# A change to a kernel

A Trainium2 kernel in raw Bass. Each change is traced through the code before it is run; then its result is given, and at the end why.

## The inputs

From the reference program:

~~~python
D_MODEL = 1024
BATCH = 1
SEQ = 1024
DEPTH = 2
DEC_BATCH = 1
DEC_SEQ = 32
PAST_LEN = 128
CHUNK = 64
N_META = 16
MIX_W = D_MODEL
ATTN_W = MIX_W // 2
LRU_W = MIX_W - ATTN_W
V_DIM = 64
N_HEADS = ATTN_W // V_DIM
QK_NOPE = 64
QK_ROPE = 32
Q_LORA = 768
KV_LORA = 256
LRU_BLOCKS = 8
LRU_BW = LRU_W // LRU_BLOCKS
LRU_C = 8.0
CONV_W = 4
D_FF = 4 * D_MODEL
ROPE_THETA = 10000.0
Q_BLOCK = 128
EPS = 1e-6
SM_SCALE = (QK_NOPE + QK_ROPE) ** -0.5
IN_SPLITS = (Q_LORA, Q_LORA + KV_LORA, Q_LORA + KV_LORA + QK_ROPE, Q_LORA + KV_LORA + QK_ROPE + LRU_W)
IN_W = Q_LORA + KV_LORA + QK_ROPE + 2 * LRU_W
kernel_name = "hybrid_streaming_mla_rglru_step"
_drawn_inputs = setup_inputs
def setup_inputs(seed: int = 0) -> dict:
    key = jax.random.key(seed)
    ks = jax.random.split(key, 27)
    f32 = jnp.float32
    def nrm(k, shape, scale):
        return jax.random.normal(k, shape, f32) * scale
    def gain(k, shape):
        return 1.0 + 0.02 * jax.random.normal(k, shape, f32)
    u = jax.random.uniform(ks[19], (DEPTH, LRU_W), f32, 0.9, 0.999)
    return {
        "x_prompt": nrm(ks[0], (BATCH, SEQ, D_MODEL), 1.0),
        "x_sample": nrm(ks[1], (DEC_BATCH, DEC_SEQ, D_MODEL), 1.0),
        "cache_ckv": nrm(ks[2], (DEPTH, DEC_BATCH, PAST_LEN, KV_LORA), 1.0),
        "cache_kpe": nrm(ks[3], (DEPTH, DEC_BATCH, PAST_LEN, QK_ROPE), 1.0),
        "state_lru_h": nrm(ks[4], (DEPTH, DEC_BATCH, LRU_W), 0.5),
        "state_conv": nrm(ks[5], (DEPTH, DEC_BATCH, CONV_W - 1, LRU_W), 1.0),
        "meta_tokens": nrm(ks[6], (N_META, D_MODEL), 1.0),
        "norm_mix_g": gain(ks[7], (DEPTH, D_MODEL)),
        "w_in": nrm(ks[8], (DEPTH, D_MODEL, IN_W), D_MODEL ** -0.5),
        "q_norm_g": gain(ks[9], (DEPTH, Q_LORA)),
        "w_uq": nrm(ks[10], (DEPTH, Q_LORA, N_HEADS * (QK_NOPE + QK_ROPE)), Q_LORA ** -0.5),
        "kv_norm_g": gain(ks[11], (DEPTH, KV_LORA)),
        "w_ukv": nrm(ks[12], (DEPTH, KV_LORA, N_HEADS * (QK_NOPE + V_DIM)), KV_LORA ** -0.5),
        "conv_w": nrm(ks[13], (DEPTH, CONV_W, LRU_W), CONV_W ** -0.5),
        "conv_b": nrm(ks[14], (DEPTH, LRU_W), 0.02),
        "w_gate_a": nrm(ks[15], (DEPTH, LRU_BLOCKS, LRU_BW, LRU_BW), LRU_BW ** -0.5),
        "b_gate_a": nrm(ks[16], (DEPTH, LRU_W), 0.02),
        "w_gate_x": nrm(ks[17], (DEPTH, LRU_BLOCKS, LRU_BW, LRU_BW), LRU_BW ** -0.5),
        "b_gate_x": nrm(ks[18], (DEPTH, LRU_W), 0.02),
        "lru_lambda": jnp.log(u) - jnp.log1p(-u),
        "attn_out_g": gain(ks[20], (DEPTH, ATTN_W)),
        "lru_out_g": gain(ks[21], (DEPTH, LRU_W)),
        "w_out": nrm(ks[22], (DEPTH, MIX_W, D_MODEL), MIX_W ** -0.5),
        "norm_mlp_g": gain(ks[23], (DEPTH, D_MODEL)),
        "w_up": nrm(ks[24], (DEPTH, D_MODEL, D_FF), D_MODEL ** -0.5),
        "w_down": nrm(ks[25], (DEPTH, D_FF, D_MODEL), D_FF ** -0.5),
        "final_norm_g": gain(ks[26], (D_MODEL,)),
    }
def setup_inputs(seed=0):
    import zlib
    import numpy as np
    out = dict(_drawn_inputs(seed))
    spreads = {}
    factors = {'q_norm_g': 4.24,
     'b_gate_a': 8.0,
     'b_gate_x': 5.473,
     'attn_out_g': 11.875,
     'lru_out_g': 11.527,
     'norm_mlp_g': 2.893,
     'final_norm_g': 7.96}
    for name, (base, spread) in spreads.items():
        noise = np.random.default_rng([zlib.crc32(name.encode()), seed]).standard_normal(out[name].shape)
        drawn = base * np.exp(spread * noise) if base else spread * noise
        out[name] = __import__('jax').numpy.asarray(drawn.astype(out[name].dtype))
    for name, factor in factors.items():
        out[name] = (out[name] * factor).astype(out[name].dtype)
    return out
~~~

## The kernel

This version passes the check below. Parts that the changes do not touch are left out, as marked.

~~~python
from contextlib import ExitStack
import numpy as np
import concourse.bass as bass
from concourse import mybir
F32 = mybir.dt.float32
F32R = mybir.dt.float32r
ALU = mybir.AluOpType
ACT = mybir.ActivationFunctionType
AX_X = mybir.AxisListType.X
P = 128
DM, SEQ, DEPTH, DEC, PAST = 1024, 1024, 2, 32, 128
NMETA, QL, KVL, ROPE, NOPE, NH, LRU, ATT, CW, DFF = 16, 768, 256, 32, 64, 8, 512, 512, 4, 4096
VD = 64
EPS = 1e-6
SM_SCALE = float((NOPE + ROPE) ** -0.5)
STREAM = NMETA + SEQ
TOK = STREAM + DEC
T = TOK + 2
CH = T // 3
KW = 1296
# ... lines 21 to 30 left out
U_SMIX = 0
U_XR, U_GATE, U_GR, U_CKV = [1, 2, 3, 4], [5, 9, 13, 17], [7, 8, 11, 12], [15, 16]
U_KR, U_SKV, U_SQ = 19, 21, 28
U_CQ = [20, 22, 23, 24, 25, 26]
U_UQ = [27, 29, 30, 31, 32, 33]
U_SY, U_V, U_K = 34, 35, 45
U_OY, U_SO, U_OO, U_SMLP, U_MLP = [49, 50, 51, 53, 54, 55, 56, 57], 52, 58, 66, 67
NU = U_MLP + GROUPS * 2 * GT
READ = {U_SMIX: ("root", 1), U_KR: ("kr_ev", 1), U_SKV: ("root", 2), U_SQ: ("root", 3), U_SY: ("root", 4), U_SO: ("root", 5), U_SMLP: ("root", 6)}
for _c in range(4):
    READ[U_XR[_c]] = ("xr_ev", _c + 1)
    READ[U_GR[_c]] = ("gr_ev", _c + 1)
    READ[U_GATE[_c]] = ("gate_r", _c + 1)
    READ[U_GATE[_c] + 1] = ("gate_i", _c + 1)
    READ[U_UQ[_c]] = ("qn_raw", _c + 1) if _c < 2 else ("qn", _c + 1)
    READ[U_K + _c] = ("kf", _c + 1)
for _c in range(2):
    READ[U_CKV[_c]] = ("ckv_ev", _c + 1)
    READ[U_UQ[4 + _c]] = ("qr_ev", _c + 1)
for _c in range(6):
    READ[U_CQ[_c]] = ("cq_ev", _c + 1)
for _c in range(8):
# ... lines 53 to 59 stand in the diff
    LAST_UNIT[B_GR[_c]] = U_GR[_c]
    LAST_UNIT[B_GATE[_c]] = U_GATE[_c] + 1
    LAST_UNIT[B_OO + _c] = U_OO + 2 * _c + 1
for _c in range(2):
    LAST_UNIT[B_CKV[_c]] = U_CKV[_c]
for _c in range(6):
    LAST_UNIT[B_CQ[_c]] = U_CQ[_c]
# ... lines 67 to 70 left out
for _c, _m in enumerate(OY_TILES):
    LAST_UNIT[B_OY + _c] = U_OY[OY_ORDER.index(_m[-1])]
for _c in range(2 * GT * GROUPS):
    LAST_UNIT[B_MLP + _c] = U_MLP + _c
WCOLS = {b: 1024 for b in range(NB)}
for _c in range(4):
    WCOLS[B_GATE[_c]] = 256
for _c in range(6):
    WCOLS[B_UQ + _c] = 768
WCOLS[B_OY + 3] = WCOLS[B_OY + 4] = 512
V_GMIX, V_QG, V_KVG, V_CW, V_CB, V_BA, V_BX, V_LAM, V_AG, V_LG, V_MG, V_GNEXT = 0, 8, 14, 16, 32, 36, 40, 44, 48, 52, 56, 64
NVEC = 72
META_ROWS = NMETA
PAIRS = [(9, META2, META_ROWS, 0, 272, 0), (9, META2, META_ROWS, 272, 384, 0), (9, META2, META_ROWS, 656, 384, 0)]
for _t in range(8):
    _q = NMETA + 128 * _t
    for _lo, _hi in ((0, 272), (272, 656), (656, STREAM)):
        if _hi > _q:
# ... lines 89 to 100 stand in the diff
VTILES = [NMETA + 128 * t for t in range(8)] + [STREAM, META2]
VW = 65 * NH
def o_place(q0):
    if q0 >= STREAM:
        return 5, 272 + q0 - STREAM
# ... lines 106 to 110 left out
FIRST = [min(i for i, x in enumerate(PAIRS) if group(x[3]) == g) for g in range(4)]
LAST = [max(i for i, x in enumerate(PAIRS) if group(x[3]) == g) for g in range(4)]
MAXES = []
for _t in range(7):
# ... lines 115 to 122 left out
    MAXES.append((_b, _r))
MAXES.append(([(0, NMETA + 896, 0, 512), (1, NMETA + 896, 512, 464)], [(0, P, 0, 976, 0, 7)]))
MAXES.append(([(0, NMETA + 896, 784, 256)], [(64, P, 192, 64, 1, 7)]))
MAXES.append(([(0, 0, 0, 256)], [(0, NMETA, 0, NMETA, 0, 8)]))
MAXES.append(([(0, TOK - P, STREAM, 256)], [(96, P, 0, KEY_END - STREAM, 0, 9)]))
def _both(a, b):
# ... lines 129 to 141 stand in the diff
    with ctx:
        enter = ctx.enter_context
        TB, KB = T * 4, KW * 4
        total = 6 * 4096 + 8 * TB + 16 * TB + 8 * TB + 64 + 4 * TB + 2 * KB + KB + 2 * TB + TB
        base = -(-nc.sbuf_base // 32) * 32
        enter(nc.sbuf_tensor("arena", [P, (total + 64) // 4], F32))
# ... lines 148 to 153 left out
        def place(name, region, offset, cols, dt=F32):
            return nc.alloc_sbuf_tensor_at(name, [P, cols], dt, offset=regions[region] + offset, align_bytes=8)
# ... lines 156 to 171 left out
        xch, xcl = tiles("xcs", "X", 6, 2, F32R)
        sqa, sqt = tiles("sqa", "X", 6, 2)
        rs = place("rs", "RS", 0, T)
        cqh, cql = tiles("cqh", "R", 0, 6, F32R), tiles("cql", "R", 8, 6, F32R)
        ckvh = [place("ckvh0", "R", 6 * TB, KW, F32R), place("ckvh1", "R", 14 * TB, KW, F32R)]
        ckvl = [place(f"ckvl{i}", "CK", i * KB, KW, F32R) for i in range(2)]
        qn, qr = tiles("qn", "X", 0, 4), tiles("qr", "X", 4, 2)
# ... lines 179 to 199 stand in the diff
        yh = tiles("yh", "R", 8, 4, F32R)
        yl = tiles("yl", "R", 12, 4, F32R)
        oh, ol = tiles("oh", "X", 4, 4, F32R), tiles("ol", "X", 0, 4, F32R)
        osq = place("osq", "CK", 0, T)
        osqt = place("osqt", "CK", TB, T)
        msq = place("msq", "CS", TB, T)
        xmh, xml = tiles("xmh", "R", 8, 8, F32R), tiles("xml", "R", 0, 8, F32R)
        fh, fl = tiles("fh", "X", 0, 8, F32R), tiles("fl", "G", 0, 8, F32R)
        def sb(name, shape, dt=F32):
            return enter(nc.sbuf_tensor(name, shape, dt))
# ... lines 210 to 224 left out
        ps = enter(nc.psum_tensor("ps", [P, 8, 512], F32))
# ... lines 226 to 230 left out
        S = {}
        for name, per in (
# ... lines 233 to 237 left out
            ("gate_r", 4), ("gate_t", 4), ("gate_i", 4), ("root_t", 4), ("lru_w", 4), ("hid", 4),
            ("gr_ev", 4), ("g_sq", 4), ("g_cube", 4), ("g_tanh", 4), ("y", 4),
            ("ckv_ev", 2), ("ckv_sq", 2), ("ckv_sum", 1), ("ckv_n", 2), ("ckv_hi", 2), ("ckv_lo", 2),
# ... lines 241 to 251 stand in the diff
            ("yout", 8), ("y_st", 0),
        ):
            sem(name, per)
# ... lines 255 to 259 left out
        def slot(u):
            return ps[:, 3 * (u % 2):3 * (u % 2) + 3, 0:CH]
        def half(e):
            return slice(64 * e, 64 * e + 64)
        def wait_alone(engine, name, value):
            value = engine.to_reg(value)
            engine.wait_ge(S["const_in"], 64)
            engine.wait_ge(S[name], value)
# ... lines 268 to 273 stand in the diff
            sp.dma_start(ident[:, :], ident_in[0]).then_inc(S["const_in"], 16)
            sp.dma_start(fg[:, :], fgain).then_inc(S["const_in"], 16)
            for m in range(8):
                sp.dma_start(x[m], xT[m]).then_inc(S[f"x_load{m}"], 16)
            with sp.Fori(0, DEPTH) as L:
                def w(name, k):
                    assert k > 0, name
                    sp.wait_ge(S[name], L * PER[name] + k)
# ... lines 282 to 299 left out
                for h in range(NH):
                    if h in (0, 4):
                        sp.wait_ge(S["qr"], queries_turned[h // 4])
                    if h == 0:
                        sp.wait_ge(S["mm"], y_squares_read)
                    src = qr[h // 4][32 * (h % 4):32 * (h % 4) + 32, :]
                    sp.dma_start(ra[h // 2][PE_ROWS[h % 2], :], src).then_inc(S[f"ra{h // 4}"], 16)
                wait_alone(sp, "w_lo", L * NB + 30)
                sp.dma_start(raw[0][:, :], wst[L * NB + 30]).then_inc(S["raw0"], 16)
                for h in range(NH + 1):
                    if h < NH:
# ... lines 311 to 315 left out
                        if h == 0:
                            sp.wait_ge(S["slot_const"], rows_set)
                        for part, rows in ((0, mth), (1, mtl)):
                            q, m = qs[e][part][:, :].bitcast(F32), rows[:, :].bitcast(F32)
                            sp.dma_start(q[r, NMETA:STREAM].rearrange("a (t n) -> a t n", t=8), m[0:8, :]).then_inc(S["aug"], 16)
                            sp.dma_start(q[r, 0:NMETA], m[8:9, 0:NMETA]).then_inc(S["aug"], 16)
                            sp.dma_start(q[r, STREAM:TOK], m[9:10, P - DEC:P]).then_inc(S["aug"], 16)
                    if h == 6:
                        w("q_lo", 6)
                        for m in (5, 6, 7):
                            sp.dma_start(x[m], x_scr[m]).then_inc(S[f"x_in{m}"], 16)
                    if h == 0:
                        wait_alone(sp, "w_lo", L * NB + 31)
# ... lines 329 to 335 stand in the diff
                            w("sum_out", 16 * (k + 1))
                            flat = sum_scr[2 * j:2 * j + 2, :].rearrange("a (r n) -> (a r) n", r=8)
                            sp.dma_start(comp[:, :], flat).then_inc(S["sum_in"], 16)
                            w("inv", j + 1)
                            sp.dma_start(flat, comp[:, :]).then_inc(S["inv_out"], 16)
                            w("inv_out", 16 * (j + 1))
# ... lines 342 to 353 left out
        def _(pe):
            PASSES = (("h", "h"), ("h", "l"), ("l", "h"))
            with pe.Fori(0, DEPTH) as L:
                def w(name, k):
                    assert k > 0, name
                    pe.wait_ge(S[name], L * PER[name] + k)
# ... lines 360 to 362 left out
                def product(dst, u, b, woff, rhs_h, rhs_l, ready=None):
# ... lines 364 to 366 left out
                    for k in range(n):
                        if ready:
                            ready(k)
                        for i, (a, c) in enumerate(PASSES):
                            wt = (whi if a == "h" else wlo)[b % 2][:, woff + 128 * k:woff + 128 * k + 128]
                            r = (rhs_h if c == "h" else rhs_l)[k]
                            for q in range(3):
                                mm = nc.tensor.matmul(dst(q), wt, r(q), start=(k == 0 and i == 0), stop=(k == n - 1 and i == 2))
                    mm.then_inc(S["mm"], 1)
# ... lines 376 to 379 left out
                def norm_sum(u, tile):
                    take(u)
                    for q in range(3):
                        mm = nc.tensor.matmul(ps[:, 3 * (u % 2) + q, 0:CH], ones[:, :], tile[:, q * CH:(q + 1) * CH], start=True, stop=True)
                    mm.then_inc(S["mm"], 1)
# ... lines 385 to 421 left out
                for t in range(10):
                    u = U_V + t
                    take(u)
                    c0 = VTILES[t]
                    for k in range(2):
                        for i, (a, c) in enumerate((("h", "h"), ("h", "l"), ("l", "h"))):
                            mm = nc.tensor.matmul(ps[:, 3 * (u % 2), :], (ckvh if a == "h" else ckvl)[k][:, c0:c0 + P],
                                                  (whi if c == "h" else wlo)[B_UV % 2][:, 512 * k:512 * k + 512],
                                                  start=(k == 0 and i == 0), stop=(k == 1 and i == 2))
                    mm.then_inc(S["mm"], 1)
# ... lines 432 to 437 left out
                def max_step(h, s):
                    e = h % 2
                    rows = slice(0, MAX_ROWS[e])
# ... lines 441 to 447 left out
                    for bank, q0, k0, n in MAXES[s][0]:
                        mm = nc.tensor.matmul(ps[:, 3 + bank, 0:n], qs[e][0][rows, q0:q0 + P], ks[e][0][rows, k0:k0 + n], start=True, stop=True)
                    mm.then_inc(S["mxmm"], 1)
                def max_rows(h):
                    w("mxc", h + 1)
                    nc.tensor.transpose(ps[:, 3, 0:P], mx[:, :], ident[:, :]).then_inc(S["mxt"], 1)
# ... lines 454 to 459 left out
                for gi in range(NH * NP + LAG):
                    h, i = divmod(gi, NP)
                    e = h % 2
                    if h < NH:
                        rows = slice(0, ALL_ROWS[e])
                        _, k0, _, q0, n, _ = PAIRS[i]
# ... lines 466 to 470 left out
                        for j, (a, c) in enumerate(PASSES):
                            mm = nc.tensor.matmul(ps[:, gi % 3, 0:n], ks[e][0 if a == "h" else 1][rows, k0:k0 + P],
                                                  qs[e][0 if c == "h" else 1][rows, q0:q0 + n], start=(j == 0), stop=(j == 2))
                        mm.then_inc(S["s"], 1)
                    if h + 1 < NH:
                        if i in MX_AT:
                            max_step(h + 1, MX_AT.index(i))
                        if i == MX_END + 1:
                            max_rows(h + 1)
                    if gi >= LAG:
                        gk = gi - LAG
# ... lines 482 to 499 stand in the diff
                    for n, m in enumerate(ms):
                        i = OY_ORDER.index(m)
                        if i == 3:
# ... lines 503 to 516 left out
                with pe.Fori(0, GROUPS) as gg:
                    for k in range(2 * GT):
# ... lines 519 to 526 left out
                        for kk in range(8):
                            if k == GT:
                                pe.wait_ge(S["f_lo"], L * PER["f_lo"] + gg * GT + (kk + 1))
                            for i, (a, c) in enumerate(PASSES):
                                wt = (whi if a == "h" else wlo)[b % 2][:, 128 * kk:128 * kk + 128]
                                for q in range(3):
                                    mm = nc.tensor.matmul(ps[:, 3 * (u % 2) + q, 0:CH], wt, (rh if c == "h" else rl)[kk](q),
                                                          start=(kk == 0 and i == 0), stop=(kk == 7 and i == 2))
                        mm.then_inc(S["mm"], 1)
            pe.wait_ge(S["sq_sum"], DEPTH * 7 + 7)
            pe.wait_ge(S["res_add"], DEPTH * PER["res_add"])
            for q in range(3):
                mm = nc.tensor.matmul(ps[:, q, 0:CH], ones[:, :], msq[:, q * CH:(q + 1) * CH], start=True, stop=True)
            mm.then_inc(S["mm"], 1)
        @block.scalar
        def _(act):
            act.dma_start(vecs[:, :], vec[0]).then_inc(S["const_in"], 16)
            act.wait_ge(S["const_in"], 64)
            for m in range(8):
                act.wait_ge(S[f"x_load{m}"], 16)
                nc.scalar.activation(xgh[m][:, :], x[m], ACT.Copy, scale=col(V_GMIX + m)).then_inc(S["xg_hi"], 1)
# ... lines 548 to 551 left out
            with act.Fori(0, DEPTH) as L:
                def w(name, k):
                    assert k > 0, name
                    act.wait_ge(S[name], L * PER[name] + k)
                def split(b):
# ... lines 557 to 560 left out
                    nc.scalar.activation(whi[b % 2][:, 0:n], raw[b % 2][:, 0:n], ACT.Copy).then_inc(S["w_hi"], 1)
                def root(u, dst, dim):
                    w("mm", u + 1)
                    nc.scalar.activation(chunks(dst), slot(u), ACT.Sqrt, scale=1.0 / dim, bias=eps[:, 0:1]).then_inc(S["root"], 1)
                def xc_hi(c):
# ... lines 566 to 568 left out
                    nc.scalar.activation(xch[:, :], xc[c][:, :], ACT.Copy).then_inc(S["xc_hi"], 1)
# ... lines 570 to 650 left out
                for c in range(6):
                    if c == 1:
                        cq_square(5)
                    nc.scalar.activation(cqh[c][:, :], cq[c][:, :], ACT.Copy, scale=col(V_QG + c)).then_inc(S["cq_hi"], 1)
                split(22)
                w("ckv_full", 1)
                for c in range(2):
                    nc.scalar.activation(ckvh[c][:, :], ckv[c][:, :], ACT.Copy).then_inc(S["ckv_hi"], 1)
                def queries_out(c):
                    w("mm", U_UQ[c] + 1)
                    w("cq_lo", 6)
                    nc.scalar.activation(chunks(qn[c]), slot(U_UQ[c]), ACT.Copy).then_inc(S["qn_raw"], 1)
# ... lines 663 to 668 left out
                for c in range(4):
                    w("y", 4)
                    if c >= 2:
                        w("y_sum", c - 1)
                    nc.scalar.activation((t4[:, 0:T] if c else t3[:, :]), g[c][:, :], ACT.Square).then_inc(S["y_sq"], 1)
                for b in (25, 26, 27):
                    split(b)
                w("qr_ev", 2)
                root(U_SY, rs, LRU)
                split(28)
# ... lines 679 to 687 stand in the diff
                    b0 = 3 * ((U_K + j) % 2)
                    nc.scalar.activation(kf[j][:, :].rearrange("p (c n) -> p c n", c=3), ps[:, b0:b0 + 3, 0:KCH], ACT.Copy).then_inc(S["kf"], 1)
                w("kpe", 16 * 8)
                for e in range(2):
                    nc.scalar.activation(ks[e][0][PE_ROWS[e], :], kpe[PE_ROWS[e], :], ACT.Copy).then_inc(S["kslot_hi"], 1)
                split(29)
                split(30)
                def shift_hi(h):
                    w("mxt", h + 1)
# ... lines 697 to 732 stand in the diff
                    if c == 0:
                        w("y_n", 4)
                    nc.scalar.activation(yh[c][:, :], g[c][:, :], ACT.Copy, scale=col(V_LG + c)).then_inc(S["y_hi"], 1)
# ... lines 736 to 744 left out
                for j in range(4):
                    w("o_n", j + 1)
                    nc.scalar.activation(oh[j][:, :], o[j][:, :], ACT.Copy, scale=col(V_AG + j)).then_inc(S["o_hi"], 1)
# ... lines 748 to 750 left out
                for m in range(8):
# ... lines 752 to 754 left out
                    nc.scalar.activation(xmh[m][:, :], x[m], ACT.Copy, scale=col(V_MG + m)).then_inc(S["xm_hi"], 1)
# ... lines 756 to 761 left out
                def mlp_group(gg, last):
                    for k in range(2 * GT):
                        if not (last and k >= 2 * GT - 2):
                            b = B_MLP + k + 2
                            act.wait_ge(S["mm"], L * NU + gg * (2 * GT) + (U_MLP + k + 1))
                            act.wait_ge(S[f"raw{b % 2}"], L * PER["raw0"] + gg * (16 * GT) + 16 * (b // 2 + 1))
                            nc.scalar.activation(whi[b % 2][:, :], raw[b % 2][:, :], ACT.Copy).then_inc(S["w_hi"], 1)
                        if k < GT:
# ... lines 770 to 772 left out
                            nc.scalar.activation(fh[k][:, :], msq[:, :], ACT.Copy).then_inc(S["f_hi"], 1)
                        elif last:
                            m = k - GT
                            w("res_add", GROUPS * 8 + m + 1)
                            nc.scalar.activation(xgh[m][:, :], x[m], ACT.Copy, scale=col(V_GNEXT + m)).then_inc(S["xg_hi"], 1)
# ... lines 778 to 783 left out
            act.wait_ge(S["mm"], DEPTH * NU + 1)
            act.wait_ge(S["sq_sum"], DEPTH * 7 + 7)
            nc.scalar.activation(chunks(rs), ps[:, 0:3, 0:CH], ACT.Sqrt, scale=1.0 / DM, bias=eps[:, 0:1]).then_inc(S["root"], 1)
        @block.vector
        def _(dve):
# ... lines 789 to 792 left out
            for m in range(8):
                dve.wait_ge(S["xg_hi"], m + 1)
                V.scalar_tensor_tensor(out=xgl[m][:, :], in0=x[m], scalar=col(V_GMIX + m), in1=xgh[m][:, :].bitcast(F32),
                                       op0=ALU.mult, op1=ALU.subtract).then_inc(S["xg_lo"], 1)
# ... lines 797 to 802 left out
            with dve.Fori(0, DEPTH) as L:
                def w(name, k):
                    assert k > 0, name
                    dve.wait_ge(S[name], L * PER[name] + k)
# ... lines 807 to 821 left out
                def lo(dst, src, hi, name, gain=None):
# ... lines 823 to 827 left out
                def conv(c, block=None):
# ... lines 829 to 835 left out
                    for src, n, dst in ((t4[:, :], STREAM, xc[c][:, 0:STREAM]), (xs[:, c, :], DEC + 2, xc[c][:, STREAM:T])):
                        link(V.tensor_scalar(dst, src[:, 3:3 + n], col(V_CW + 4 * c + 3), col(V_CB + c), ALU.mult, ALU.add))
                        for k in (2, 1, 0):
                            ins = V.scalar_tensor_tensor(out=dst, in0=src[:, k:k + n], scalar=col(V_CW + 4 * c + k), in1=dst,
# ... lines 840 to 946 left out
                for c in range(2):
# ... lines 948 to 950 left out
                    ins = V.memset(ckv[c][:, KEY_END:KW], 0.0)
                ins.then_inc(S["ckv_full"], 1)
# ... lines 953 to 962 left out
                V.tensor_copy(hbuf[:, 3, 1:2], xc[3][:, TOK - 1:TOK]).then_inc(S["hid_out"], 1)
# ... lines 964 to 976 left out
                for c in range(2):
                    w("qn_raw", c + 1)
                    V.tensor_tensor(qn[c][:, :], qn[c][:, :], rs[:, :], ALU.mult).then_inc(S["qn"], 1)
                scaled(U_UQ[2], qn[2], rs, "qn")
                split(25)
                scaled(U_UQ[3], qn[3], rs, "qn")
                split(26)
                scaled(U_UQ[4], qr[0], rs, "qr_ev")
                wait_alone(dve, "qr_ev", L * PER["qr_ev"] + 1)
                rotate(qr[0][:, :], rtmp[:, :], "qr")
                split(27)
# ... lines 988 to 1011 stand in the diff
                        w("qn", 4)
                        w("kf", 4)
                    if h == 4:
                        w("ra1", 64)
                    if h >= 2:
                        w("s", (h - 1) * NP)
                    if h % 2 == 1 and h >= 3:
                        V.memset(qs[1][0][32:33, :].bitcast(F32), 0.0)
# ... lines 1020 to 1032 stand in the diff
                        w("mxt", h)
                    for lo_, hi_, c0, n, second, c in MAXES[s][1]:
                        dst = (mx2 if second else mx)[lo_:hi_, c:c + 1]
                        ins = V.reduce_max(dst, ps[lo_:hi_, 3:5, :].rearrange("p a n -> p (a n)")[:, c0:c0 + n], AX_X)
                    ins.then_inc(S["mxred"], 1)
                def both_halves(h):
                    w("mxred", (h + 1) * NMX)
                    V.tensor_tensor(mx[64:P, 0:8], mx[64:P, 0:8], mx2[64:P, :], ALU.max).then_inc(S["mxc"], 1)
                def shift_lo(h):
# ... lines 1042 to 1068 stand in the diff
                both_halves(0)
                shift_lo(0)
                split(29)
                split(30)
                for h in range(NH):
# ... lines 1074 to 1095 stand in the diff
                invert(3)
                def add_up(u, m, name):
                    w("mm", u + 1)
# ... lines 1099 to 1134 left out
                def mlp_group(gg, last):
                    for k in range(2 * GT):
                        if not (last and k >= 2 * GT - 2):
                            b = B_MLP + k + 2
                            dve.wait_ge(S["w_hi"], L * NB + gg * (2 * GT) + (b + 1))
                            V.tensor_tensor(wlo[b % 2][:, :], raw[b % 2][:, :], whi[b % 2][:, :].bitcast(F32), ALU.subtract).then_inc(S["w_lo"], 1)
                        u = U_MLP + k
                        dve.wait_ge(S["mm"], L * NU + gg * (2 * GT) + (u + 1))
                        if k < GT:
# ... lines 1144 to 1146 left out
                            V.tensor_tensor(fl[k][:, :], msq[:, :], fh[k][:, :].bitcast(F32), ALU.subtract).then_inc(S["f_lo"], 1)
# ... lines 1148 to 1171 left out
        def _(pool):
            G = nc.gpsimd
# ... lines 1174 to 1178 left out
            with pool.Fori(0, DEPTH) as L:
                def w(name, k, alone=False):
                    assert k > 0, name
                    if alone:
                        wait_alone(pool, name, L * PER[name] + k)
                    else:
                        pool.wait_ge(S[name], L * PER[name] + k)
                def sum_squares(acc, tmp, n, sq, out):
                    for m in range(1, n):
# ... lines 1188 to 1190 left out
                        G.tensor_tensor(acc, acc, tmp, ALU.add).then_inc(S[out], 1)
                def cube(c):
                    w("g_sq", c + 1, alone=True)
                    G.tensor_scalar(t2[:, :], t2[:, :], 0.044715, 1.0, ALU.mult, ALU.add).then_inc(S["g_poly"], 1)
                    w("g_poly", c + 1)
                    G.tensor_tensor(t2[:, :], t2[:, :], g[c][:, :], ALU.mult).then_inc(S["g_cube"], 1)
# ... lines 1197 to 1205 left out
                pool.dma_start(kpe_out[L], kpe[0:ROPE, 0:TOK]).then_inc(S["kpe_out"], 16)
                w("ckv_full", 1, alone=True)
                for c in range(2):
                    pool.dma_start(ckv_out[L, c], ckv[c][:, 0:TOK]).then_inc(S["kv_out"], 16)
# ... lines 1210 to 1213 left out
                sum_squares(t3[:, :], t4[:, 0:T], 4, "y_sq", "y_sum")
                w("kf", 4)
                w("qr", 2)
# ... lines 1217 to 1223 stand in the diff
                        n_row += 1
# ... lines 1225 to 1237 stand in the diff
                    w("res_add", GROUPS * 8 + m + 1, alone=True)
                    save_x(m)
                    if m:
# ... lines 1241 to 1243 left out
                        G.tensor_tensor(msq[:, :], msq[:, :], rs[:, :], ALU.add).then_inc(S["sq_sum"], 1)
# ... lines 1245 to 1250 left out
def kernel(**inputs):
# ... lines 1252 to 1313 left out
    inv = (f32(10000.0) ** (-np.arange(0, ROPE, 2, dtype=f32) / f32(ROPE))).astype(f32)
# ... lines 1315 to 1338 left out
~~~

## The check

Each version is built for the chip and then run in the instruction-level simulator with its race detector on. The run must end, and the outputs must be finite and agree with the reference within bounds. A version can fail by a data race, a semaphore race, a deadlock, NaN or inf, wrong values, a read of memory that it has not written, or a refusal by the build. The simulator fills memory that was never written with NaN and refuses most reads of bytes that still belong to an earlier tile. The race detector takes semaphore waits and drains, with what follows from them, as order. Queue order serves between TensorE's matmuls and transposes, except in the row-tile case below; on another engine it does not order a compute instruction's write after an earlier compute instruction's read, whatever the distance. It also counts as data races, when nothing orders them, two engines on one PSUM bank and 32-partition quadrant, reads included; two matmuls from different row tiles of one tiling mode into one bank and quadrant; and two Pool instructions in which different Q7 cores both read or both write the same 16 partitions, the cores being counted from each operand's start partition. A wait on an engine's compute instruction covers its earlier compute instructions. Most reads of SBUF or PSUM bytes last written under another tensor's name are refused, padding included.

## Change 1, to the kernel above

~~~diff
--- before.py
+++ after.py
@@ -53,7 +53,7 @@
     READ[U_OY[_c]] = ("oy_ev", _c + 1)
     READ[U_OO + _c] = ("res_add", _c + 1)
 for _c in range(10):
-    READ[U_V + _c] = ("v_lo", _c + 1)
+    READ[U_V + _c] = ("v_ev", _c + 1)
 LAST_UNIT = {}
 for _c in range(4):
     LAST_UNIT[B_XR[_c]] = U_XR[_c]
@@ -89,12 +89,10 @@
             _q0 = max(_q, _lo)
             PAIRS.append((_t, NMETA + 128 * _t, P, _q0, _hi - _q0, 1 if _q0 == _q else 0))
 SAMPLE_PAIRS = [(8, STREAM, P, STREAM, DEC, 0), (9, META2, NMETA + 32, STREAM, DEC, 0)]
-_DIAG = sorted((x for x in PAIRS if x[5]), key=lambda x: {0: 0, 2: 1, 5: 2}.get(x[0], 3 + x[0]))
-_REST = [x for x in PAIRS if not x[5]]
-_REST = _REST[:-1] + SAMPLE_PAIRS[:1] + _REST[-1:] + SAMPLE_PAIRS[1:]
-PAIRS = [y for x in zip(_REST, _DIAG) for y in x] + _REST[len(_DIAG):]
+PAIRS = [x for x in PAIRS if x[3] < 272] + SAMPLE_PAIRS + [x for x in PAIRS if 272 <= x[3] < 656] + [x for x in PAIRS if x[3] >= 656]
 NP = len(PAIRS)
 LAG = 3
+OUT_LAG = LAG + 1
 MX_AT = [3, 4, 5, 6, 7, 8, 9, 10]
 MX_END = MX_AT[-1] + 1
 DVE_CHAIN = 82
@@ -129,13 +127,15 @@
     return a[0] + [(1, *x[1:]) for x in b[0]], a[1] + [(lo, hi, 512 + c0, *rest) for lo, hi, c0, *rest in b[1]]
 MAXES = [_both(MAXES[0], MAXES[1]), _both(MAXES[2], MAXES[9]), *MAXES[3:8], _both(MAXES[8], MAXES[10])]
 NMX = len(MAXES)
-BUF, P32_BEFORE, PH_BEFORE = [], [], []
+P_RING = 4
+BUF, P_BEFORE = [], []
 for _g in range(NH * NP):
     _same = [g for g in range(_g) if PAIRS[g % NP][5] == PAIRS[_g % NP][5]]
-    _ring = 2 if PAIRS[_g % NP][5] else 3
-    BUF.append((len(_same) % 2, len(_same) % _ring))
-    P32_BEFORE.append(_same[-2] if len(_same) >= 2 else None)
-    PH_BEFORE.append(_same[-_ring] if len(_same) >= _ring else None)
+    BUF.append(len(_same) % P_RING)
+    P_BEFORE.append(_same[-P_RING] if len(_same) >= P_RING else None)
+O_BANKS = [5, 6, 7]
+BANK_FIRST = [FIRST[0], FIRST[1], FIRST[2]]
+BANK_LAST = [LAST[3], LAST[1], LAST[2]]
 def trunk(nc, xT, wst, vec, fgain, ropeC, ropeS, ident_in, past_ckv, past_kpe, h0, conv0,
           yT, ckv_out, kpe_out, h_out, conv_out, x_scr, sum_scr):
     ctx = ExitStack()
@@ -179,21 +179,16 @@
         rtmp = place("rtmp", "X", 6 * TB, T)
         kf = [place(f"kf{i}", "R", 8 * TB + i * KB, KW) for i in range(4)]
         ra = [place(f"ra{i}", "F", 20992 + i * TB, T) for i in range(3)] + [place("ra3", "R", 20992, T)]
-        vh, vl = place("vh", "F", 0, 10 * VW, F32R), place("vl", "R", 0, 10 * VW, F32R)
+        v = place("v", "F", 0, 10 * VW)
         qs = [[place("qeh", "R", 6 * TB, T, F32R), place("qel", "R", 7 * TB, T, F32R)],
               [place("qoh", "CS", 0, T, F32R), place("qol", "CS", TB, T, F32R)]]
         ke = 8 * TB + 4 * KB
         ks = [[place("keh", "R", ke, KW, F32R), place("kel", "R", ke + KB, KW, F32R)],
               [place("koh", "CK", 0, KW, F32R), place("kol", "CK", KB, KW, F32R)]]
-        pd = [place(f"pd{i}", "X", 4 * TB + 1536 * i, 384) for i in range(2)]
-        pn = [place(f"pn{i}", "X", 4 * TB + 1536 * (2 + i), 384) for i in range(2)]
-        phd = [place(f"phd{i}", "X", 4 * TB + 1536 * (4 + i), 384, F32R) for i in range(2)]
-        phn = [place(f"phn{i}", "RS", 1536 * i, 384, F32R) for i in range(2)] + [place("phn2", "R", ke + 2 * KB, 384, F32R)]
-        pl = [place(f"pl{i}", "X", 4 * TB + 1536 * (6 + i), 384, F32R) for i in range(2)]
-        pl.append(place("pl2", "R", ke + 2 * KB + 1536, 384, F32R))
-        def p_buffers(g):
-            n32, nh = BUF[g]
-            return ((pd[n32], phd[nh]) if PAIRS[g % NP][5] else (pn[n32], phn[nh])) + (pl[g % 3],)
+        pd = [place(f"pd{i}", "X", 4 * TB + 1536 * i, 384) for i in range(P_RING)]
+        pn = [place(f"pn{i}", "X", 4 * TB + 1536 * (P_RING + i), 384) for i in range(P_RING)]
+        def p_tile(g):
+            return (pd if PAIRS[g % NP][5] else pn)[BUF[g]]
         rc = place("rc", "X", 4 * TB + 1536 * 8, T)
         srow = place("srow", "KP", 0, T)
         o = tiles("o", "X", 0, 4)
@@ -241,11 +236,11 @@
             ("kr_ev", 1), ("kpe_new", 1), ("kpe_meta", 1), ("kpe", 16 * 8), ("kpe_out", 16), ("kv_out", 32), ("ckv_full", 1), ("hid_out", 1), ("small_out", 32), ("g_poly", 4), ("spw_abs", 1), ("spw_exp", 1), ("sp2", 1),
             ("cq_ev", 6), ("cq_sq", 6), ("cq_sum", 5), ("cq_hi", 6), ("cq_lo", 6),
             ("qn_raw", 2), ("qn", 4), ("qr_ev", 2), ("qr", 2), ("ra0", 16 * 4), ("ra1", 16 * 4),
-            ("y_sq", 4), ("y_sum", 3), ("y_n", 4), ("v_one", 1), ("v_hi", 10), ("v_lo", 10), ("kf", 4),
+            ("y_sq", 4), ("y_sum", 3), ("y_n", 4), ("v_one", 1), ("v_ev", 10), ("kf", 4),
             ("kslot_hi", 2), ("kslot_lo", 2),
-            ("slot_const", 1), ("row_set", 12), ("q_hi", NH), ("q_lo", NH), ("s", NH * NP), ("p", NH * NP), ("p_lo", NH * NP),
+            ("slot_const", 1), ("row_set", 12), ("q_hi", NH), ("q_lo", NH), ("s", NH * NP), ("p", NH * NP),
             ("pv", NH * NP), ("mxmm", NH * NMX), ("mxred", NH * NMX), ("mxc", NH), ("mxt", NH), ("mt_hi", NH), ("mt_lo", NH),
-            ("aug", 16 * 6 * NH), ("o_ev", 2 * NH), ("s_ev", 2 * NH), ("sum_out", 16 * NH), ("sum_in", 16 * 4), ("inv", 4), ("inv_out", 16 * 4),
+            ("aug", 16 * 6 * NH), ("o_ev", 3 * NH), ("s_ev", 3 * NH), ("sum_out", 16 * NH), ("sum_in", 16 * 4), ("inv", 4), ("inv_out", 16 * 4),
             ("inv_in", 16 * NH), ("o", 4), ("o_sq", 4), ("o_sum", 3), ("o_n", 4), ("o_hi", 4), ("o_lo", 4),
             ("y_hi", 4), ("y_lo", 4), ("oy_ev", 8), ("xm_hi", 8), ("xm_lo", 8), ("xm_sq", 8), ("xm_sum", 7),
             ("relu", GROUPS * GT), ("f_sq", GROUPS * GT), ("f_hi", GROUPS * GT), ("f_lo", GROUPS * GT), ("res_add", 8 + GROUPS * 8),
@@ -268,6 +263,9 @@
         PE_ROWS = [slice(64, 96), slice(0, 32)]
         SHIFT_ROW = [96, 32]
         MAX_ROWS, ALL_ROWS = [96, P], [97, P]
+        def slot_parts(h):
+            j, e = h // 2, h % 2
+            return (qs[e], qn[j], half(e)), (qs[e], ra[j], PE_ROWS[e]), (ks[e], kf[j], half(e))
         @block.sync
         def _(sp):
             sp.dma_start(ones[:, :], ident_in[1]).then_inc(S["const_in"], 16)
@@ -329,7 +327,7 @@
                         sp.dma_start(raw[1][:, :], wst[L * NB + 31]).then_inc(S["raw1"], 16)
                     if h >= 1:
                         k = h - 1
-                        w("s_ev", 2 * (k + 1))
+                        w("s_ev", 3 * (k + 1))
                         sp.dma_start(sum_scr[k:k + 1, :], srow[64 * (k % 2):64 * (k % 2) + 1, 0:TOK]).then_inc(S["sum_out"], 16)
                         if k % 2 == 1:
                             j = k // 2
@@ -482,18 +480,17 @@
                         hk, k = divmod(gk, NP)
                         kt, _, n_rows, q0, n, _ = PAIRS[k]
                         bank, c0 = o_place(q0)
-                        _, hi, lo = p_buffers(gk)
-                        w("p_lo", gk + 1)
-                        if k in (0, 2) and hk >= 1:
-                            w("o_ev", 2 * hk - 1 + k // 2)
-                            w("s_ev", 2 * hk - 1 + k // 2)
+                        w("p", gk + 1)
+                        if k in BANK_FIRST and hk >= 1:
+                            n_out = 3 * (hk - 1) + BANK_FIRST.index(k) + 1
+                            w("o_ev", n_out)
+                            w("s_ev", n_out)
                         v0 = VW * kt + 65 * hk
-                        for j, (v, p) in enumerate(((vh, hi), (vl, hi), (vh, lo))):
-                            mm = nc.tensor.matmul(ps[0:65, bank, c0:c0 + n], v[0:n_rows, v0:v0 + 65], p[0:n_rows, 0:n],
-                                                  start=(k in FIRST and j == 0), stop=(k in LAST and j == 2))
+                        mm = nc.tensor.matmul(ps[0:65, bank, c0:c0 + n], v[0:n_rows, v0:v0 + 65], p_tile(gk)[0:n_rows, 0:n],
+                                              start=(k in FIRST), stop=(k in LAST))
                         mm.then_inc(S["pv"], 1)
-                w("o_ev", 2 * NH)
-                w("s_ev", 2 * NH)
+                w("o_ev", 3 * NH)
+                w("s_ev", 3 * NH)
                 w("mxt", NH)
                 w("mt_lo", NH)
                 for bi, ms in enumerate(OY_TILES):
@@ -679,9 +676,9 @@
                 w("v_one", 1)
                 for t in range(10):
                     w("mm", U_V + t + 1)
-                    dst = vh[:, VW * t:VW * (t + 1)].rearrange("p (h d) -> p h d", h=NH)[:, :, 0:64]
+                    dst = v[:, VW * t:VW * (t + 1)].rearrange("p (h d) -> p h d", h=NH)[:, :, 0:64]
                     nc.scalar.activation(dst, ps[:, 3 * ((U_V + t) % 2), :].rearrange("p (h d) -> p h d", h=NH), ACT.Copy)\
-                        .then_inc(S["v_hi"], 1)
+                        .then_inc(S["v_ev"], 1)
                 w("cq_lo", 6)
                 for j in range(4):
                     w("mm", U_K + j + 1)
@@ -697,36 +694,38 @@
                     if h:
                         w("aug", 16 * 6 * h)
                     nc.scalar.activation(mth[0:10, :], ps[0:10, 3, 0:P], ACT.Copy, scale=-1.0).then_inc(S["mt_hi"], 1)
-                def o_out(h):
-                    w("pv", (h + 1) * NP)
+                def o_out(h, n):
+                    w("pv", h * NP + BANK_LAST[n] + 1)
                     d, r = o[h // 2], half(h % 2)
-                    nc.scalar.activation(d[r, 0:272], ps[0:64, 5, 0:272], ACT.Copy)
-                    nc.scalar.activation(d[r, STREAM:TOK], ps[0:64, 5, 272:272 + DEC], ACT.Copy).then_inc(S["o_ev"], 1)
-                    nc.scalar.activation(d[r, 272:STREAM].rearrange("p (a n) -> p a n", a=2), ps[0:64, 6:8, 0:384], ACT.Copy).then_inc(S["o_ev"], 1)
+                    if n == 0:
+                        nc.scalar.activation(d[r, 0:272], ps[0:64, 5, 0:272], ACT.Copy)
+                        nc.scalar.activation(d[r, STREAM:TOK], ps[0:64, 5, 272:272 + DEC], ACT.Copy).then_inc(S["o_ev"], 1)
+                    else:
+                        c0 = 272 + 384 * (n - 1)
+                        nc.scalar.activation(d[r, c0:c0 + 384], ps[0:64, O_BANKS[n], 0:384], ACT.Copy).then_inc(S["o_ev"], 1)
                 shift_hi(0)
                 w("row_set", 12)
                 for gi in range(NH * NP):
                     h, i = divmod(gi, NP)
                     _, _, rows, _, n, diag = PAIRS[i]
-                    whole, hi, _ = p_buffers(gi)
+                    dst = p_tile(gi)
                     w("s", gi + 1)
-                    if PH_BEFORE[gi] is not None:
-                        w("pv", PH_BEFORE[gi] + 1)
-                    if P32_BEFORE[gi] is not None:
-                        w("p_lo", P32_BEFORE[gi] + 1)
+                    if P_BEFORE[gi] is not None:
+                        w("pv", P_BEFORE[gi] + 1)
                     src = ps[:, gi % 3, :]
-                    for dst in (hi, whole):
-                        if diag:
-                            nc.scalar.activation(dst[0:64, 0:64], src[0:64, 0:64], ACT.Exp, scale=SM_SCALE)
-                            ins = nc.scalar.activation(dst[:, 64:n], src[:, 64:n], ACT.Exp, scale=SM_SCALE)
-                        else:
-                            ins = nc.scalar.activation(dst[0:rows, 0:n], src[0:rows, 0:n], ACT.Exp, scale=SM_SCALE)
+                    if diag:
+                        nc.scalar.activation(dst[0:64, 0:64], src[0:64, 0:64], ACT.Exp, scale=SM_SCALE)
+                        ins = nc.scalar.activation(dst[:, 64:n], src[:, 64:n], ACT.Exp, scale=SM_SCALE)
+                    else:
+                        ins = nc.scalar.activation(dst[0:rows, 0:n], src[0:rows, 0:n], ACT.Exp, scale=SM_SCALE)
                     ins.then_inc(S["p"], 1)
-                    if i == LAG - 1 and h >= 1:
-                        o_out(h - 1)
+                    for n_bank in range(3):
+                        hb, ib = divmod(gi - OUT_LAG - BANK_LAST[n_bank], NP)
+                        if ib == 0 and hb >= 0:
+                            o_out(hb, n_bank)
                     if i == MX_END + 1 and h + 1 < NH:
                         shift_hi(h + 1)
-                o_out(NH - 1)
+                o_out(NH - 1, 2)
                 for m in range(5):
                     act.dma_start(x[m], x_scr[m]).then_inc(S[f"x_in{m}"], 16)
                 for c in range(4):
@@ -988,24 +987,14 @@
                 scaled(U_UQ[5], qr[1], rs, "qr_ev")
                 w("y_sum", 3)
                 w("mm", U_SY + 1)
-                V.memset(vh[:, :].bitcast(F32).rearrange("p (t d) -> p t d", d=65)[:, :, 64:65], 1.0)
-                V.memset(vl[:, :].bitcast(F32).rearrange("p (t d) -> p t d", d=65)[:, :, 64:65], 0.0).then_inc(S["v_one"], 1)
+                V.memset(v[:, :].rearrange("p (t d) -> p t d", d=65)[:, :, 64:65], 1.0).then_inc(S["v_one"], 1)
                 split(28)
-                for t in range(10):
-                    w("v_hi", t + 1)
-                    hi = vh[:, VW * t:VW * (t + 1)].rearrange("p (h d) -> p h d", h=NH)[:, :, 0:64]
-                    dst = vl[:, VW * t:VW * (t + 1)].rearrange("p (h d) -> p h d", h=NH)[:, :, 0:64]
-                    V.tensor_tensor(dst, ps[:, 3 * ((U_V + t) % 2), :].rearrange("p (h d) -> p h d", h=NH), hi.bitcast(F32), ALU.subtract)\
-                        .then_inc(S["v_lo"], 1)
                 wait_alone(dve, "qr_ev", L * PER["qr_ev"] + 2)
                 w("qr", 1)
                 rotate(qr[1][:, :], rtmp[:, :], "qr")
                 rstd(rs, 4)
                 for c in range(4):
                     V.tensor_tensor(g[c][:, :], g[c][:, :], rs[:, :], ALU.mult).then_inc(S["y_n"], 1)
-                def slot_parts(h):
-                    j, e = h // 2, h % 2
-                    return (qs[e], qn[j], half(e)), (qs[e], ra[j], PE_ROWS[e]), (ks[e], kf[j], half(e))
                 def load_hi(h):
                     if h == 0:
                         w("ra0", 64)
@@ -1020,13 +1009,6 @@
                     for dst, src, rows in slot_parts(h):
                         ins = V.tensor_copy(dst[0][rows, :], src[rows, :])
                     ins.then_inc(S["q_hi"], 1)
-                def load_lo(h, part):
-                    dst, src, rows = slot_parts(h)[part]
-                    if part == 0:
-                        w("q_hi", h + 1)
-                    ins = V.tensor_tensor(dst[1][rows, :], src[rows, :], dst[0][rows, :].bitcast(F32), ALU.subtract)
-                    if part == 2:
-                        ins.then_inc(S["q_lo"], 1)
                 def reduce_max(h, s):
                     w("mxmm", h * NMX + s + 1)
                     if s == 0 and h:
@@ -1042,27 +1024,28 @@
                     w("mt_hi", h + 1)
                     V.scalar_tensor_tensor(out=mtl[0:10, :], in0=ps[0:10, 3, 0:P], scalar=-1.0, in1=mth[0:10, :].bitcast(F32),
                                            op0=ALU.mult, op1=ALU.subtract).then_inc(S["mt_lo"], 1)
-                def sums_out(h):
-                    w("pv", (h + 1) * NP)
-                    if h >= 2:
-                        w("sum_out", 16 * (h - 1))
+                def sums_out(h, n):
+                    w("pv", h * NP + BANK_LAST[n] + 1)
+                    if h >= 2 and n == 0:
+                        w("sum_out", 16 * h)
                     r = slice(64 * (h % 2), 64 * (h % 2) + 1)
-                    V.tensor_copy(srow[r, 0:272], ps[64:65, 5, 0:272])
-                    V.tensor_copy(srow[r, STREAM:TOK], ps[64:65, 5, 272:272 + DEC]).then_inc(S["s_ev"], 1)
-                    V.tensor_copy(srow[r, 272:STREAM].rearrange("p (a n) -> p a n", a=2), ps[64:65, 6:8, 0:384]).then_inc(S["s_ev"], 1)
+                    if n == 0:
+                        V.tensor_copy(srow[r, 0:272], ps[64:65, 5, 0:272])
+                        V.tensor_copy(srow[r, STREAM:TOK], ps[64:65, 5, 272:272 + DEC]).then_inc(S["s_ev"], 1)
+                    else:
+                        c0 = 272 + 384 * (n - 1)
+                        V.tensor_copy(srow[r, c0:c0 + 384], ps[64:65, O_BANKS[n], 0:384]).then_inc(S["s_ev"], 1)
                 def invert(j):
                     w("sum_in", 16 * (j + 1))
                     V.reciprocal(comp[:, :], comp[:, :]).then_inc(S["inv"], 1)
                 def divide(j):
                     w("inv_in", 32 * (j + 1))
-                    w("o_ev", 2 * (2 * j + 2))
+                    w("o_ev", 3 * (2 * j + 2))
                     V.memset(o[j][:, TOK:T], 0.0)
                     V.tensor_tensor(o[j][:, 0:TOK], o[j][:, 0:TOK], rc[:, 0:TOK], ALU.mult).then_inc(S["o"], 1)
                 load_hi(0)
                 for s in range(NMX):
                     reduce_max(0, s)
-                    if s < 3:
-                        load_lo(0, s)
                     if s in (3, 4):
                         w("kslot_hi", s - 2)
                         lo(ks[s - 3][1][PE_ROWS[s - 3], :], kpe[PE_ROWS[s - 3], :], ks[s - 3][0][PE_ROWS[s - 3], :], "kslot_lo")
@@ -1074,22 +1057,21 @@
                     for i in range(NP):
                         if i == 0 and h + 1 < NH:
                             load_hi(h + 1)
-                        if i == LAG - 1 and h >= 1:
-                            sums_out(h - 1)
+                        for n_bank in range(3):
+                            hb, ib = divmod(h * NP + i - OUT_LAG - BANK_LAST[n_bank], NP)
+                            if ib == 0 and hb >= 0:
+                                sums_out(hb, n_bank)
                         if h + 1 < NH:
                             if i in MX_AT:
                                 reduce_max(h + 1, MX_AT.index(i))
                             if i == MX_END:
                                 both_halves(h + 1)
-                                load_lo(h + 1, 0)
                                 shift_lo(h + 1)
-                                load_lo(h + 1, 1)
-                                load_lo(h + 1, 2)
-                        if h in (2, 4, 6) and i == 8:
+                        if h in (2, 4, 6) and i == 16:
                             invert(h // 2 - 1)
                         if h in (3, 5, 7) and i == MX_END:
                             divide((h - 3) // 2)
-                sums_out(NH - 1)
+                sums_out(NH - 1, 2)
                 for c in range(4):
                     w("y_hi", c + 1)
                     lo(yl[c][:, :], g[c][:, :], yh[c][:, :], "y_lo", col(V_LG + c))
@@ -1217,7 +1199,7 @@
                 w("ra1", 64, alone=True)
                 n_row = 0
                 for k in range(2):
-                    for dst, value in ((pd[k][:, 0:64], 0.0), (phd[k][:, 0:64].bitcast(F32), 0.0), (ks[0][k][96:97, :].bitcast(F32), 1.0 - k),
+                    for dst, value in ((pd[k][:, 0:64], 0.0), (pd[2 + k][:, 0:64], 0.0), (ks[0][k][96:97, :].bitcast(F32), 1.0 - k),
                                        (ks[1][k][32:64, :].bitcast(F32), 0.0),
                                        (qs[0][k][96:97, :].bitcast(F32), 0.0), (qs[1][k][32:64, :].bitcast(F32), 0.0)):
                         G.memset(dst, value).then_inc(S["row_set"], 1)
@@ -1225,13 +1207,11 @@
                         w("row_set", n_row, alone=True)
                 G.memset(ks[1][0][32:33, :].bitcast(F32), 1.0).then_inc(S["slot_const"], 1)
                 w("slot_const", 1)
-                for gi in range(NH * NP):
-                    _, _, rows, _, n, _ = PAIRS[gi % NP]
-                    whole, hi, lo = p_buffers(gi)
-                    w("p", gi + 1)
-                    if gi >= 3:
-                        w("pv", gi - 2)
-                    G.tensor_tensor(lo[0:rows, 0:n], whole[0:rows, 0:n], hi[0:rows, 0:n].bitcast(F32), ALU.subtract).then_inc(S["p_lo"], 1)
+                for h in range(NH):
+                    w("q_hi", h + 1)
+                    for dst, src, rows in slot_parts(h):
+                        ins = G.tensor_tensor(dst[1][rows, :], src[rows, :], dst[0][rows, :].bitcast(F32), ALU.subtract)
+                    ins.then_inc(S["q_lo"], 1)
                 sum_squares(osq[:, :], osqt[:, :], 4, "o_sq", "o_sum")
                 sum_squares(msq[:, :], rs[:, :], 8, "xm_sq", "xm_sum")
                 for m in range(8):
~~~

### Trace

1. Inventory of the hunks.
- `READ[U_V+c]` becomes `v_ev`.
- PAIRS is regrouped; `OUT_LAG` = 4; `P_RING` = 4; `BANK_FIRST`/`BANK_LAST` are new.
- `vh`/`vl` become one F32 `v`. The P tiles become four `pd` and four `pn` in X; the RS and R tiles go.
- Semaphores: `v_hi`, `v_lo`, `p_lo` go; `o_ev`, `s_ev` count 3 per head.
- SP waits `s_ev` 3(k+1).
- PE: one F32 matmul per pair, waits on `p`, per-bank waits.
- ACT: one exp per pair, `o_out(h, n)` per bank.
- DVE: loses the `v_lo` loop and `load_lo`; gets `sums_out(h, n)`; `invert` moves to i == 16.
- Pool: memsets pd[2+k]; computes `q_lo` in place of `p_lo`.

2. PAIRS by hand. Queries below 272: meta (0, 272), t0 (16, 256, diag), t1 (144, 128, diag): indices 0 to 2. Samples: 3, 4. Queries 272 to 655: meta, t0 to t4: 5 to 10. The rest: meta, t0 to t7: 11 to 19. NP = 20. With the samples as group 3, FIRST holds 0, 3, 5, 11, `BANK_FIRST` = [0, 5, 11] and `BANK_LAST` = [4, 10, 19]. Lines 106 to 110, with `group`, are left out.

3. Does the sample's `start=True` at k=3 spoil bank 5? The Trainium skill's PSUM page says `first_mm` clears the written bits of the whole bank over the written quadrants, not the data. Group 0 made its last addition at k=2, and columns 272 to 303 are disjoint from 0 to 271. Its sums stay. Each group's opening pair covers all of its columns: 272, 32, 384, 384.

4. Operands of the PV matmul. `v` and `p_tile` are both F32, the output is fp32, n is at most 384. The `v` bytes are 10*520*4 = 20800, below ra0 at 20992. Ones come from the DVE memset (`v_one`), the rest from ACT. U_K+1 reuses the slot of U_V+9, so PE's `READ` wait is `v_ev` 10 before any PV. The memset and ACT's writes are therefore ordered ahead of the reads.

5. P tiles. Eight of 1536 bytes fill 4TB to 4TB+12288, where `rc` starts. They lie on `qr` (8592 bytes) and `rtmp`. Pool waits `qr` 2 and `ra1` 64 before its memsets, and ACT waits `row_set` 12 before its exps, so pn in the rtmp bytes is ordered. pd[2] at 3072 is in qr[0], whose DMA readers raise `ra0`, and no `ra0` wait stands among Pool's printed lines. Is that new? pd[0] is memset over other columns of the same qr[0], read by the same four DMAs. An order that covers those DMAs for pd[0] covers them for the later pd[2], so no access in a new relation arises. pd[3] at 4608 is in qr[1], covered by `ra1`.

6. P contents and reuse. Diag rows 64 to 127 of columns 0 to 63 need zeros: all four pd are memset, still twelve `row_set` increments. ACT overwrites only after `w("pv", P_BEFORE[gi] + 1)`, with P_BEFORE at most gi-4. PV(gi-4) is issued at PE step gi-1, before S(gi), so the wait can always be met.

7. Output trips. Bank n of head h leaves at gi = 20h + `BANK_LAST[n]` + 4: i = 8, i = 14, and i = 3 of the next head. The last head's n = 2 would be at 163, past 159, and is called after the loop. Increments come in the order 3h+1, 3h+2, 3h+3. PE before k=0, 5, 11 of head hk waits 3(hk-1)+1, +2, +3: the right bank each time, reached by steps 20(hk-1)+8, +14, and 20hk+3, against PE steps 20hk+3, +8, +14. The equal-looking 20hk+3 steps belong to banks 7 and 5 respectively, so no cycle appears.

8. Bank conflicts. ACT reads partitions 0 to 63 of bank 5, 6 or 7; DVE reads partition 64, another quadrant. PE has moved to a later bank by then, and S uses banks 0 to 2, maxima 3 and 4. No shared bank and quadrant remains unordered.

9. Does `w("sum_out", 16 * h)` in `sums_out(h, 0)` hang? At h=2, i=8 it needs two row DMAs. The second waits `s_ev` 6, which DVE gives at h=2, i=3. An earlier wait of SP is on `inv` at even h; `invert` runs at i=16 of that head, before the next head's i=8. SP's `inv` wait in turn needs only `sum_in`, which needs no later DVE step. The count is also the total issued so far: the next DMA awaits `s_ev` 3(h+1), so no later DMA can fill it. The srow reuse of head h-2 is covered.

10. Earlier output into `o`, which shares X tiles 0 to 3 with `qn`. `o_out(h, 0)` writes the rows of half h%2 of o[h//2]. Pool's read of those `qn` rows precedes `q_lo` h+1, which head h's S products must follow, and `pv` follows S. Head h+1's qn rows in the same tile are the other half. PE's own `q_lo` wait is in left-out lines 466 to 470.

11. Pool's `q_lo`. It waits `q_hi` h+1. For h at least 2, DVE waited `s` (h-1)*20 first, so PE has finished with the lo slots of head h-2. DVE's later overwrite of the hi slots waits for S of that head, hence for Pool's reads. At h=0, `kf` 4 ends PE's reads of `ckvh`, whose bytes the slots reuse. The operands share start partitions and lie in SBUF.

12. Q7 cores, counted from the start partition. Even heads: rows 0:64 use cores 0 to 3, rows 64:96 cores 0, 1. Odd heads: rows 64:128 cores 0 to 3, rows 0:32 cores 0, 1. Partitions 64 to 79 always fall to core 0, 80 to 95 to core 1, 0 to 31 to cores 0, 1. The GPSIMD page warns that consecutive Pool instructions are no barrier, but no two of these give the same 16 partitions to different cores. The earlier memsets end at `w("slot_const", 1)`; the 128-row `sum_squares` comes after `o_sq`, downstream of all heads.

13. Removed DVE blocks. The `v_hi` waits go with the PSUM reads they protected. `rotate` keeps its `qr_ev` wait, the `g` multiply follows `w("y_sum", 3)`, and `load_hi(0)` waits `kf` 4. SP's `w("q_lo", 6)` before loading x[5..7] still covers the `ra` readers, now DVE and Pool, as `q_lo` implies `q_hi`.

14. `divide` at i=11 waits 3(2j+2) for heads finished at i=3 of the previous head or earlier; `shift_lo` at i=11 awaits ACT's step 12, which needs no later DVE work. Neither closes a cycle.

15. Weighing: no fault was found on the printed lines. The riskiest new access is Pool's `q_lo` over shifting row ranges, closed by `w("q_hi", h + 1)` and the matching cores. Left-out waits are the remaining doubt. The forecast is a pass.

Verdict before the run: it passes the check (chance of passing: 83 in 100).

### Result

The version passed the check. It also gave the right result on a Trainium2 chip.

## Why change 1 passed

A near version failed with a semaphore race:

~~~text
SemaphoreRace: DVE (I-9270) waits for semaphore $202 sum_out >= 16, which can be met by SP (I-362) (incremented it to 16) and also by SP (I-375) (incremented it to 32): on hardware the wait may pass after either.
~~~

From that version to this one:

~~~diff
--- before.py
+++ after.py
@@ -1028,5 +1028,5 @@
                     w("pv", h * NP + BANK_LAST[n] + 1)
                     if h >= 2 and n == 0:
-                        w("sum_out", 16 * (h - 1))
+                        w("sum_out", 16 * h)
                     r = slice(64 * (h % 2), 64 * (h % 2) + 1)
                     if n == 0:
~~~

It could most easily have broken at the `sum_out` wait in `sums_out(h, n)`. SP issues the row DMA for k=1 after `w("s_ev", 3 * (k + 1))`, that is 6. DVE reaches 6 at head 2, i=3. `sums_out(2, 0)` runs at head 2, i=8, so both row DMAs, raising `sum_out` to 16 and then 32, may be in flight.

The near version waited `16 * (h - 1)` = 16 there, which either increment can meet: the message names the ones to 16 and to 32. The message's DVE wait is this one: the two versions differ in this line alone, and `16 * (h - 1)` is 16 only at h=2.

`w("sum_out", 16 * h)` asks for 32, the total that can have been issued: the DMA for k=2 waits `s_ev` 9, which DVE gives only later.

Before the change, `16 * (h - 1)` was safe because `invert` stood at i == 8 of heads 2, 4 and 6, ahead of the `sums_out` at i=2 of the next head. Its `sum_in` wait follows SP's `w("sum_out", 16 * (k + 1))`. Now bank 0 leaves at i=8, ahead of `invert` at i=16.

The rule that decides it is the checker's semaphore race, stated in the message. The DMA page agrees: two DMAs in flight on one semaphore can pass a lower wait early.

The trace in hindsight. The forecast was right, and step 9 decided it: "no later DMA can fill it", because the next row DMA needs `s_ev` 3(h+1), given after the wait. It closes the race of the near version. Recounted: 20 pairs, `BANK_LAST` [4, 10, 19], drains at i = 8, 14 and 3 of the next head, 163 for the last. Step 10 placed PE's `q_lo` wait in left-out lines, and step 4 relied on a slot wait inside `take`, also left out. Step 5 argued from pd[0] because no `ra0` wait of Pool is printed. The result settles these for the checker; the chip run gave the right result.

To carry over. When outputs are drained earlier than before, recheck each wait on a DMA semaphore in the moved code: each increment that its value does not count must be ordered after the wait or after the increments that it counts, or earlier waits or drains, with what follows from them, must already have ordered the engine after increments that reach the value it asks for.
